# A change to a kernel

A Trainium2 kernel in Tile. Each change is traced through the code before it is run; then its result is given, and at the end why.

## The inputs

From the reference program:

~~~python
D_MODEL = 1024
BATCH = 1
SEQ = 256
DEPTH = 1
D_A = D_MODEL // 2
GMLP_GROUPS = 4
GMLP_CHUNK = 128
D_B = D_MODEL // 2
CONV_WIDTH = 31
HEAD_DIM = 64
N_HEADS = D_MODEL // 128
D_C = N_HEADS * HEAD_DIM
MOBA_BLOCK = 256
MOBA_TOPK = 3
Q_CHUNK = 128
N_BRANCH = 3
D_BRANCH = 512
W_IN_COLS = 3 * D_A + 3 * D_B + 4 * D_C + N_BRANCH * D_MODEL
ALPHA = (2 * DEPTH) ** 0.25
BETA = (8 * DEPTH) ** -0.25
LN_EPS = 1e-5
kernel_name = "hybrid_gmlp_conformer_moba_deepnorm"
_first_inputs = setup_inputs
_narrow_inputs = setup_inputs
_drawn_inputs = setup_inputs
def setup_inputs(seed: int = 0) -> dict:
    key = jax.random.key(seed)
    ks = jax.random.split(key, 16)
    f32 = jnp.float32
    cg_t = GMLP_CHUNK
    return {
        "x": jax.random.normal(ks[0], (BATCH, SEQ, D_MODEL), f32),
        "w_in": jax.random.normal(ks[1], (DEPTH, D_MODEL, W_IN_COLS), f32) * D_MODEL ** -0.5,
        "sg_w": jax.random.normal(ks[2], (DEPTH, GMLP_GROUPS, cg_t, cg_t), f32) * cg_t ** -0.5,
        "sg_b": 1.0 + 0.01 * jax.random.normal(ks[3], (DEPTH, GMLP_GROUPS, cg_t), f32),
        "v_ln_g": 1.0 + 0.02 * jax.random.normal(ks[4], (DEPTH, D_A), f32),
        "v_ln_b": 0.02 * jax.random.normal(ks[5], (DEPTH, D_A), f32),
        "conv_w": jax.random.normal(ks[6], (DEPTH, CONV_WIDTH, D_B), f32) * CONV_WIDTH ** -0.5,
        "conv_b": 0.02 * jax.random.normal(ks[7], (DEPTH, D_B), f32),
        "cv_ln_g": 1.0 + 0.02 * jax.random.normal(ks[8], (DEPTH, D_B), f32),
        "cv_ln_b": 0.02 * jax.random.normal(ks[9], (DEPTH, D_B), f32),
        "w_branch": jax.random.normal(ks[10], (DEPTH, N_BRANCH, D_BRANCH, D_MODEL), f32) * (D_BRANCH ** -0.5) * BETA,
        "w_out": jax.random.normal(ks[11], (DEPTH, D_MODEL, D_MODEL), f32) * (D_MODEL ** -0.5) * BETA,
        "ln_g": 1.0 + 0.02 * jax.random.normal(ks[12], (DEPTH, D_MODEL), f32),
        "ln_b": 0.02 * jax.random.normal(ks[13], (DEPTH, D_MODEL), f32),
    }
def setup_inputs(seed=0):
    import zlib
    import numpy as np
    out = dict(_first_inputs(seed))
    spreads = {}
    factors = {'sg_b': 8.0,
     'v_ln_g': 8.0,
     'v_ln_b': 8.0,
     'conv_b': 8.0,
     'cv_ln_g': 8.0,
     'cv_ln_b': 8.0,
     'ln_g': 2.886,
     'ln_b': 2.747}
    for name, (base, spread) in spreads.items():
        noise = np.random.default_rng([zlib.crc32(name.encode()), seed]).standard_normal(out[name].shape)
        drawn = base * np.exp(spread * noise) if base else spread * noise
        out[name] = jnp.asarray(drawn.astype(out[name].dtype))
    for name, factor in factors.items():
        out[name] = (out[name] * factor).astype(out[name].dtype)
    return out
def setup_inputs(seed=0):
    out = dict(_narrow_inputs(seed))
    wider = {'sg_b': 12.0,
     'v_ln_g': 9.47,
     'v_ln_b': 8.46,
     'cv_ln_g': 8.6,
     'cv_ln_b': 8.63,
     'ln_g': 3.24,
     'ln_b': 3.25}
    for name, times in wider.items():
        mean = out[name].mean()
        out[name] = (mean + times * (out[name] - mean)).astype(out[name].dtype)
    return out
def setup_inputs(seed=0):
    import zlib
    import numpy as np
    out = dict(_drawn_inputs(seed))
    spreads = {}
    factors = {}
    for name, (base, spread) in spreads.items():
        noise = np.random.default_rng([zlib.crc32(name.encode()), seed]).standard_normal(out[name].shape)
        drawn = base * np.exp(spread * noise) if base else spread * noise
        out[name] = jnp.asarray(drawn.astype(out[name].dtype))
    for name, factor in factors.items():
        out[name] = (out[name] * factor).astype(out[name].dtype)
    return out
~~~

## The kernel

This version passes the check below.

~~~python
from contextlib import ExitStack
import concourse.bass as bass
import concourse.tile as tile
from concourse import mybir
from concourse.masks import make_identity
from concourse._compat import with_exitstack
F32 = mybir.dt.float32
F32R = mybir.dt.float32r
BF16 = mybir.dt.bfloat16
AF = mybir.ActivationFunctionType
ALU = mybir.AluOpType
AX = mybir.AxisListType
P = 128
S = 256
D = 1024
KD = D // P
DA = 512
G = 4
H = 8
HD = 64
TAPS = 31
NCH = 4
EPS = 1e-5
ALPHA = 2.0 ** 0.25
BIG = 3.0e38
DIST = 384
WARM = 14
MIDDLE, LATE = slice(512, 704), slice(704, 1024)
CONV = 2
SPLITS = {2: 4, 3: 4, 38: 2, 39: 2, 40: 4, 41: 4}
A_U, A_V, A_G, B_VAL, B_GLU, B_G, C_Q, C_K, C_V, C_G, MERGE = [DA * i for i in range(11)]
PLAN = [
    ("tok", "a_v", A_V), ("ch", "b_glu", B_GLU), ("ch", "b_val", B_VAL), ("ch", "c_q", C_Q),
    ("ch", "c_k", C_K), ("tok", "c_v", C_V), ("tok", "a_u", A_U), ("tok", "a_g", A_G),
    ("ch", "c_g", C_G), ("ch", "b_g", B_G),
    ("tok", "m0a", MERGE), ("tok", "m0b", MERGE + 512), ("br", "br0", 0),
    ("tok", "m2a", MERGE + 2 * D), ("tok", "m2b", MERGE + 2 * D + 512), ("br", "br2", 2),
    ("tok", "m1a", MERGE + D), ("tok", "m1b", MERGE + D + 512), ("br", "br1", 1),
    ("out", "out", 0), ("out", "out", 512),
]
NW = 2 * len(PLAN)
def lay_out_weights(np, w_in, w_branch, w_out):
    parts = []
    for kind, _, c in PLAN:
        for half in range(2):
            if kind == "tok":
                a = w_in[512 * half:512 * (half + 1), c:c + 512].reshape(4, P, 1, 512)
            elif kind == "ch":
                a = w_in[:, c + 256 * half:c + 256 * (half + 1)].reshape(8, P, 2, P)
            elif kind == "br":
                a = w_branch[c][:, 512 * half:512 * (half + 1)].reshape(4, P, 1, 512)
            else:
                a = w_out[512 * half:512 * (half + 1), c:c + 512].reshape(4, P, 1, 512)
            parts.append(a.transpose(1, 2, 0, 3).reshape(P, 2048))
    return np.stack(parts)
@with_exitstack
def hybrid_kernel(ctx: ExitStack, tc: tile.TileContext, xt, x, wts, sgw, chan, rows, out):
    nc = tc.nc
    const = ctx.enter_context(tc.tile_pool(name="const", bufs=1))
    wp = ctx.enter_context(tc.tile_pool(name="wp", bufs=4))
    big = ctx.enter_context(tc.tile_pool(name="big", bufs=19))
    work = ctx.enter_context(tc.tile_pool(name="work", bufs=2))
    mm_ps = ctx.enter_context(tc.tile_pool(name="mm_ps", bufs=4, space=bass.MemoryType.PSUM))
    aux_ps = ctx.enter_context(tc.tile_pool(name="aux_ps", bufs=4, space=bass.MemoryType.PSUM))
    def one(shape, name, dt=F32):
        return const.tile(shape, dt, name=name)
    def four(shape, name, dt=F32):
        return big.tile([P, *shape], dt, name=name, tag="four")
    def steps(n, pieces):
        return [slice(n // pieces * i, n // pieces * (i + 1)) for i in range(pieces)]
    def split(hi, lo, src):
        nc.scalar.copy(hi, src)
        nc.vector.tensor_tensor(lo, src, hi.bitcast(F32), op=ALU.subtract)
    def mm3(o, s, m, start, stop):
        nc.tensor.matmul(o, s[0], m[0], start=start, stop=False)
        nc.tensor.matmul(o, s[0], m[1], start=False, stop=False)
        nc.tensor.matmul(o, s[1], m[0], start=False, stop=stop)
    xh = [four([4, S], f"xh{n}", F32R) for n in range(2)]
    xl = [four([4, S], f"xl{n}", F32R) for n in range(2)]
    raws, his, los = {}, {}, {}
    def load(i, pieces=1):
        raws[i] = wp.tile([P, 2048], F32, name="raw", bufs=3)
        for w in steps(2048, pieces):
            nc.sync.dma_start(raws[i][:, w], wts[i][:, w])
    def split_w(i, pieces=1):
        his[i] = wp.tile([P, 2048], F32R, name="hi")
        los[i] = wp.tile([P, 2048], F32R, name="lo")
        for w in steps(2048, pieces):
            split(his[i][:, w], los[i][:, w], raws[i][:, w])
    idle = one([P, S], "idle", BF16)
    nc.vector.memset(idle, 0.0)
    spare = aux_ps.tile([P, 512], F32, name="aux")
    for _ in range(WARM):
        nc.tensor.matmul(spare[:, 0:S], idle[:, 0:P], idle, start=True, stop=True)
    xr = [four([4, S], f"xr{n}") for n in range(2)]
    for i in range(2):
        raws[i] = wp.tile([P, 2048], F32, name="raw", bufs=3)
        his[i] = wp.tile([P, 2048], F32R, name="hi")
        los[i] = wp.tile([P, 2048], F32R, name="lo")
    for k in range(KD):
        q, kk = divmod(k, 4)
        w = slice(512 * kk, 512 * (kk + 1))
        nc.sync.dma_start(xr[q][:, kk], xt[:, k])
        for n in steps(512, 2 if k == 0 else 1):
            w = slice(512 * kk + n.start, 512 * kk + n.stop)
            nc.sync.dma_start(raws[q][:, w], wts[q][:, w])
    load(2, 2)
    for k in range(KD):
        q, kk = divmod(k, 4)
        w = slice(512 * kk, 512 * (kk + 1))
        with tc.manual_schedule(engines={mybir.EngineType.Activation, mybir.EngineType.DVE}):
            split(xh[q][:, kk], xl[q][:, kk], xr[q][:, kk])
            for n in steps(512, 2 if k == 0 else 1):
                w = slice(512 * kk + n.start, 512 * kk + n.stop)
                split(his[q][:, w], los[q][:, w], raws[q][:, w])
    load(3, 2)
    ident = one([P, P], "ident")
    make_identity(nc, ident)
    ch = one([P, NCH, TAPS + 4], "ch")
    sg_raw = one([P, G, P], "sg_raw")
    vec = four([2, DA], "vec")
    nc.sync.dma_start(vec.rearrange("p a d -> p (a d)"), rows[0:1024].partition_broadcast(P))
    vg, vb = vec[:, 0], vec[:, 1]
    nhalf = one([P, 2], "nhalf")
    nc.gpsimd.memset(nhalf, -0.5)
    ones = one([P, P], "ones")
    nc.gpsimd.memset(ones, 1.0 / DA)
    dist = one([P, DIST], "dist")
    nc.gpsimd.iota(dist[:, 0:P], pattern=[[-1, P]], base=0, channel_multiplier=1,
                   allow_small_or_imprecise_dtypes=True)
    nc.gpsimd.iota(dist[:, P:], pattern=[[-1, S]], base=P, channel_multiplier=1,
                   allow_small_or_imprecise_dtypes=True)
    nc.gpsimd.affine_select(out=dist[:, 0:P], in_=dist[:, 0:P], compare_op=ALU.is_ge, fill=BIG,
                            base=0, pattern=[[-1, P]], channel_multiplier=1)
    nc.gpsimd.affine_select(out=dist[:, P:], in_=dist[:, P:], compare_op=ALU.is_ge, fill=BIG,
                            base=P, pattern=[[-1, S]], channel_multiplier=1)
    glu = one([P, NCH, TAPS - 1 + S], "glu")
    nc.gpsimd.memset(glu[:, :, 0:TAPS - 1], 0.0)
    def more_loads():
        nc.sync.dma_start(ch, chan)
        nc.sync.dma_start(sg_raw, sgw)
        nc.gpsimd.affine_select(out=sg_raw, in_=sg_raw, compare_op=ALU.is_ge, fill=0.0, base=0,
                                pattern=[[0, G], [1, P]], channel_multiplier=-1)
    def rstd_of(var, name):
        n = var.shape[1]
        ve = work.tile([P, n], F32, name=name + "e")
        nc.vector.tensor_scalar(ve, var, EPS, None, op0=ALU.add)
        r = work.tile([P, n], F32, name=name)
        nc.gpsimd.tensor_tensor(r, ve, nhalf[:, 0:n], op=ALU.pow)
        return r
    def layer_norm_rows(dst, src, mean, rstd, g, b):
        nc.vector.scalar_tensor_tensor(dst, src, mean, g, op0=ALU.subtract, op1=ALU.mult)
        nc.vector.scalar_tensor_tensor(dst, dst, rstd, b, op0=ALU.mult, op1=ALU.add)
    def gemm_tok(i, cons, mid):
        pts = [mm_ps.tile([P, 512], F32, name="mm") for _ in range(2)]
        for k in range(KD):
            q, kk = divmod(k, 4)
            for n in steps(512, 2 if (i, k) == (0, 0) else 1):
                cols = slice(512 * kk + n.start, 512 * kk + n.stop)
                w = (his[i + q][:, cols], los[i + q][:, cols])
                for t in range(2):
                    mm3(pts[t][:, n], tuple(z[q][:, kk, P * t:P * (t + 1)] for z in (xh, xl)), w,
                        k == 0 and n.start == 0, k == KD - 1)
            if k == 3:
                mid()
        for t in range(2):
            cons(t, pts[t])
    def gemm_ch(i):
        pt = mm_ps.tile([P, 2, S], F32, name="mm")
        for c in range(2):
            for k in range(KD):
                cols = slice(P * (KD * c + k), P * (KD * c + k + 1))
                mm3(pt[:, c], (his[i][:, cols], los[i][:, cols]),
                    (xh[k // 4][:, k % 4], xl[k // 4][:, k % 4]), k == 0, k == KD - 1)
        return pt
    vn = four([2, DA], "vn")
    ya = four([2, DA], "ya")
    def use_a_v(t, pt):
        st = work.tile([P, 6], F32, name="st")
        nc.vector.bn_stats(st, pt)
        mv = work.tile([P, 2], F32, name="mv")
        nc.vector.bn_aggr(mv, st)
        r = rstd_of(mv[:, 1:2], "vr")
        layer_norm_rows(vn[:, t], pt, mv[:, 0:1], r, vg, vb)
    def spatial(t):
        pz = aux_ps.tile([P, G, P], F32, name="aux")
        for g in range(G):
            nc.tensor.matmul(pz[:, g], sg_raw[:, g], vn[:, t, P * g:P * (g + 1)], start=True, stop=True)
        nc.vector.tensor_tensor(ya[:, t].rearrange("p (g c) -> p g c", g=G), pz,
                                ch[:, :, TAPS + 3, None].to_broadcast([P, G, P]), op=ALU.add)
    sig = four([NCH, S], "sig")
    cv = four([NCH, S], "cv")
    def use_b_glu(h):
        def cons(pt):
            nc.scalar.activation(sig[:, 2 * h:2 * h + 2], pt, AF.Sigmoid)
        return cons
    def use_b_val(h):
        def cons(pt):
            nc.vector.tensor_tensor(glu[:, 2 * h:2 * h + 2, TAPS - 1:], pt, sig[:, 2 * h:2 * h + 2],
                                    op=ALU.mult)
        return cons
    def conv(j):
        for c in range(NCH):
            src = glu[:, c, j:j + S]
            w = ch[:, c, j:j + 1]
            if j == 0:
                nc.vector.tensor_scalar(cv[:, c], src, w, ch[:, c, TAPS:TAPS + 1], op0=ALU.mult,
                                        op1=ALU.add)
            else:
                nc.vector.scalar_tensor_tensor(cv[:, c], src, w, cv[:, c], op0=ALU.mult, op1=ALU.add)
    yh, yl = {}, {}
    gate_b, gate_c = four([NCH, S], "gate_b"), four([NCH, S], "gate_c")
    def new_y(n):
        yh[n], yl[n] = four([NCH, S], f"yh{n}", F32R), four([NCH, S], f"yl{n}", F32R)
    def over_channels(src, name):
        a = work.tile([P, 2, S], F32, name=name + "a", bufs=1)
        nc.gpsimd.tensor_tensor(a, src[:, 0:2], src[:, 2:4], op=ALU.add)
        b = work.tile([P, S], F32, name=name + "b", bufs=1)
        nc.gpsimd.tensor_tensor(b, a[:, 0], a[:, 1], op=ALU.add)
        return b
    sums = {}
    def conv_mean():
        sums[0] = over_channels(cv, "cs")
    def conv_centre():
        pm = aux_ps.tile([P, 512], F32, name="aux")
        nc.tensor.matmul(pm[:, 0:S], ones, sums[0], start=True, stop=True)
        nc.vector.tensor_tensor(cv, cv, pm[:, None, 0:S].to_broadcast([P, NCH, S]), op=ALU.subtract)
        sq = four([NCH, S], "sq")
        nc.scalar.activation(sq, cv, AF.Square)
        sums[1] = over_channels(sq, "cs")
    def conv_var():
        pv = aux_ps.tile([P, 512], F32, name="aux")
        for t in range(2):
            nc.tensor.matmul(pv[:, 2 * t:2 * t + 2], sums[1][:, P * t:P * (t + 1)], ones[:, 0:2],
                             start=True, stop=True)
        sums[2] = rstd_of(pv[:, 0:4:2], "br")
    def conv_scale():
        pr = aux_ps.tile([P, 512], F32, name="aux")
        for t in range(2):
            nc.tensor.transpose(pr[:, P * t:P * (t + 1)], sums[2][:, t:t + 1].to_broadcast([P, P]),
                                ident)
        nc.vector.tensor_tensor(cv, cv, pr[:, None, 0:S].to_broadcast([P, NCH, S]), op=ALU.mult)
    def conv_gate():
        for c in range(NCH):
            nc.scalar.activation(cv[:, c], cv[:, c], AF.Silu, bias=ch[:, c, TAPS + 2:TAPS + 3],
                                 scale=ch[:, c, TAPS + 1:TAPS + 2])
        y = four([NCH, S], "y1")
        nc.vector.tensor_tensor(y, cv, gate_b, op=ALU.mult)
        new_y(1)
        split(yh[1], yl[1], y)
    qs, kd = ([four([NCH, S], f"{n}{r}", F32R) for r in range(2)] for n in ("qs", "kd"))
    kl = four([NCH, S], "kl", F32R)
    own = (slice(0, HD), slice(HD, P))
    v = four([2, DA], "v")
    def use_q(h):
        def cons(pt):
            c = slice(2 * h, 2 * h + 2)
            for r in range(2):
                d, e = own[r], own[1 - r]
                nc.scalar.mul(qs[r][d, c], pt[d], HD ** -0.5)
                nc.vector.scalar_tensor_tensor(qs[r][e, c], pt[d], HD ** -0.5,
                                               qs[r][d, c].bitcast(F32), op0=ALU.mult,
                                               op1=ALU.subtract)
        return cons
    def use_k(h):
        def cons(pt):
            c = slice(2 * h, 2 * h + 2)
            for r in range(2):
                d, e = own[r], own[1 - r]
                split(kd[r][d, c], kl[d, c], pt[d])
                nc.scalar.copy(kd[r][e, c], pt[d])
        return cons
    def use_v(t, pt):
        nc.scalar.copy(v[:, t], pt)
    lg = [four([2, DIST], f"lg{j}") for j in range(H // 2)]
    nmax, tot, inv = (one([P, 2, H], n) for n in ("nmax", "tot", "inv"))
    parts = (slice(0, P), slice(P, DIST))
    def scores(j):
        pq = [aux_ps.tile([P, 512], F32, name="aux") for _ in range(2)]
        for r in range(2):
            d = own[r]
            for t in range(2):
                keys, ts = slice(0, P * (t + 1)), slice(P * t, P * (t + 1))
                nc.tensor.matmul(pq[r][:, parts[t]], qs[r][:, j, ts], kd[r][:, j, keys], start=True,
                                 stop=False)
                nc.tensor.matmul(pq[r][:, parts[t]], qs[r][d, j, ts], kl[d, j, keys], start=False,
                                 stop=True)
        for r in range(2):
            nc.vector.scalar_tensor_tensor(lg[j][:, r], dist, -(2.0 ** -(2 * j + r + 1.0)),
                                           pq[r][:, 0:DIST], op0=ALU.mult, op1=ALU.add)
    def softmax(j):
        hs = slice(2 * j, 2 * j + 2)
        for t in range(2):
            nc.vector.tensor_reduce(nmax[:, t, hs], lg[j][:, :, parts[t]], axis=AX.X, op=ALU.max,
                                    negate=True)
        for r in range(2):
            h = 2 * j + r
            for t in range(2):
                e = lg[j][:, r, parts[t]]
                nc.scalar.activation(e, e, AF.Exp, bias=nmax[:, t, h:h + 1],
                                     accum_out=tot[:, t, h:h + 1])
        nc.vector.reciprocal(inv[:, :, hs], tot[:, :, hs])
        for r in range(2):
            for t in range(2):
                e = lg[j][:, r, parts[t]]
                nc.scalar.mul(e, e, inv[:, t, 2 * j + r:2 * j + r + 1])
    att, turned = {}, {}
    def turn(j):
        for r in range(2):
            pt = aux_ps.tile([P, 512], F32, name="aux")
            for b in range(3):
                nc.tensor.transpose(pt[:, P * b:P * (b + 1)], lg[j][:, r, P * b:P * (b + 1)], ident)
            turned[r] = work.tile([P, DIST], F32, name="turned")
            nc.scalar.copy(turned[r], pt[:, 0:DIST])
    def values(j):
        if j % 2 == 0:
            att[j // 2] = aux_ps.tile([P, 2, S], F32, name="aux")
        for b, (keys, q) in enumerate(((0, slice(0, S)), (1, slice(P, S)))):
            for r in range(2):
                d = HD * (2 * j + r)
                w = turned[r][:, 0:S] if b == 0 else turned[r][:, S:]
                nc.tensor.matmul(att[j // 2][HD * r:HD * (r + 1), j % 2, q], v[:, keys, d:d + HD], w,
                                 start=b == 0, stop=b == 1)
        if j % 2 == 1:
            h = j // 2
            if h == 0:
                new_y(2)
            c = slice(2 * h, 2 * h + 2)
            y = work.tile([P, 2, S], F32, name="y")
            nc.vector.tensor_tensor(y, gate_c[:, c], att[h], op=ALU.mult)
            split(yh[2][:, c], yl[2][:, c], y)
    def use_a_u(t, pt):
        nc.vector.tensor_tensor(ya[:, t], ya[:, t], pt, op=ALU.mult)
    def use_a_g(t, pt):
        gate = work.tile([P, DA], F32, name="ga")
        nc.scalar.activation(gate, pt, AF.Silu)
        nc.vector.tensor_tensor(ya[:, t], ya[:, t], gate, op=ALU.mult)
    def turn_split(dst, t, src):
        pt = aux_ps.tile([P, NCH, P], F32, name="aux")
        for c in range(NCH):
            nc.tensor.transpose(pt[:, c], src[:, P * c:P * (c + 1)], ident)
        split(*(z[:, :, P * t:P * (t + 1)] for z in dst), pt)
    def turn_a(t):
        if t == 0:
            new_y(0)
        turn_split((yh[0], yl[0]), t, ya[:, t])
    def use_gate(gate):
        def for_half(h):
            return lambda pt: nc.scalar.activation(gate[:, 2 * h:2 * h + 2], pt, AF.Silu)
        return for_half
    gates, mixed, mth, mtl, xres, res = {}, {}, {}, {}, {}, {}
    def use_merge(n):
        def cons(t, pt):
            if t == 0:
                gates[n] = four([2, 512], "gate")
            nc.scalar.activation(gates[n][:, t], pt, AF.Sigmoid)
        return cons
    def branch(i, n):
        first, last = n == 0, n == 1
        for t in range(2):
            for half in range(2):
                pt = mm_ps.tile([P, 512], F32, name="mm")
                for c in range(NCH):
                    a = tuple(z[n][:, c, P * t:P * (t + 1)] for z in (yh, yl))
                    cols = slice(512 * c, 512 * (c + 1))
                    mm3(pt, a, (his[i + half][:, cols], los[i + half][:, cols]), c == 0, c == NCH - 1)
                if first and half == 0:
                    mixed[t] = four([D], f"mixed{t}")
                m, g = mixed[t][:, 512 * half:512 * (half + 1)], gates[half][:, t]
                if first:
                    nc.vector.tensor_tensor(m, g, pt, op=ALU.mult)
                else:
                    nc.vector.tensor_tensor(g, g, pt, op=ALU.mult)
                    nc.vector.tensor_tensor(m, m, g, op=ALU.add)
                if last and (t, half) != (0, 0):
                    turn_mixed(*((0, 0) if t == 0 else (half, 1 - half)))
    def turn_mixed(t, half):
        if t == 0:
            mth[half], mtl[half] = (four([NCH, S], f"mt{w}{half}", F32R) for w in "hl")
        turn_split((mth[half], mtl[half]), t, mixed[t][:, 512 * half:512 * (half + 1)])
    fin = one([P, 2, 4, 6], "fin")
    fvec = {}
    def late_loads():
        for t in range(2):
            xres[t] = four([D], f"xres{t}")
            nc.sync.dma_start(xres[t], x[P * t:P * (t + 1)])
        for n in range(2):
            fvec[n] = four([D], f"fvec{n}")
            r0 = 1024 + D * n
            nc.sync.dma_start(fvec[n], rows[r0:r0 + D].partition_broadcast(P))
    def out_part(i, t, c0, cols, n):
        pt = mm_ps.tile([P, 512], F32, name="mm")
        for k in range(KD):
            q, kk = divmod(k, 4)
            w0 = 512 * kk + c0 % 512
            w = (his[i + q][:, w0:w0 + cols], los[i + q][:, w0:w0 + cols])
            mm3(pt[:, 0:cols], tuple(z[q][:, kk, P * t:P * (t + 1)] for z in (mth, mtl)), w, k == 0,
                k == KD - 1)
        if c0 == 0:
            res[t] = four([D], f"res{t}")
        r = res[t][:, c0:c0 + cols]
        nc.vector.scalar_tensor_tensor(r, xres[t][:, c0:c0 + cols], ALPHA, pt[:, 0:cols],
                                       op0=ALU.mult, op1=ALU.add)
        nc.vector.bn_stats(fin[:, t, n], r)
    def finish(t, n):
        r = res[t]
        mv = work.tile([P, 2], F32, name="mv")
        nc.vector.bn_aggr(mv, fin[:, t, 0:n].rearrange("p a b -> p (a b)"))
        mean, rs = mv[:, 0:1], rstd_of(mv[:, 1:2], "vr")
        minus = work.tile([P, 1], F32, name="minus")
        nc.vector.tensor_scalar(minus, mean, -1.0, None, op0=ALU.mult)
        g, b = fvec[0], fvec[1]
        c = LATE
        nc.scalar.activation(r[:, c], r[:, c], AF.Identity, bias=minus)
        nc.gpsimd.tensor_tensor(r[:, c], r[:, c], g[:, c], op=ALU.mult)
        for c in (slice(0, MIDDLE.start), MIDDLE):
            nc.vector.scalar_tensor_tensor(r[:, c], r[:, c], mean, g[:, c], op0=ALU.subtract,
                                           op1=ALU.mult)
        c = MIDDLE
        nc.scalar.mul(r[:, c], r[:, c], rs)
        nc.gpsimd.tensor_tensor(r[:, c], r[:, c], b[:, c], op=ALU.add)
        for c in (slice(0, MIDDLE.start), LATE):
            nc.vector.scalar_tensor_tensor(r[:, c], r[:, c], rs, b[:, c], op0=ALU.mult, op1=ALU.add)
        nc.sync.dma_start(out[P * t:P * (t + 1), 0:MIDDLE.start], r[:, 0:MIDDLE.start])
        nc.scalar.dma_start(out[P * t:P * (t + 1), MIDDLE.start:], r[:, MIDDLE.start:])
    def output(i):
        out_part(i, 0, 0, 512, 0)
        turn_mixed(1, 1)
        out_part(i + 2, 0, 512, 512, 1)
        finish(0, 2)
        out_part(i, 1, 0, 512, 0)
        out_part(i + 2, 1, 512, 256, 1)
        out_part(i + 2, 1, 768, 256, 2)
        finish(1, 3)
    taps = iter(range(TAPS))
    def convs(n):
        for _, j in zip(range(n), taps):
            conv(j)
    def at(f, *args):
        return lambda: f(*args)
    AFTER = {
        "b_glu": ([more_loads], []),
        "b_val": ([at(spatial, 0)], [at(spatial, 1)]),
        "c_v": ([at(scores, 0), at(scores, 1), at(softmax, 0), at(softmax, 1)],
                [at(scores, 2), at(scores, 3), at(softmax, 2), at(softmax, 3)]),
        "a_g": ([], []),
        "c_g": ([at(turn, 0)], [at(turn_a, 0), at(values, 0), at(turn, 1)]),
        "b_g": ([at(turn_a, 1), at(values, 1), at(turn, 2)], [at(values, 2), at(turn, 3)]),
        "m0a": ([at(values, 3)], []),
        "m2a": ([conv_mean], []), "m2b": ([conv_centre], [conv_var]),
        "br2": ([], [conv_scale, conv_gate]),
        "m1b": ([], [late_loads]),
    }
    USE = {"a_v": use_a_v, "b_glu": use_b_glu, "b_val": use_b_val, "c_q": use_q, "c_k": use_k,
           "c_v": use_v, "a_u": use_a_u, "a_g": use_a_g, "c_g": use_gate(gate_c),
           "b_g": use_gate(gate_b)}
    def prefetch(i):
        if 3 < i + 3 < NW:
            load(i + 3)
        if i + 2 < NW:
            split_w(i + 2, SPLITS.get(i + 2, 1))
    for b, (kind, name, c) in enumerate(PLAN):
        i = 2 * b
        def after(half):
            for f in AFTER.get(name, ((), ()))[half]:
                f()
            if b >= 3:
                convs(CONV)
        if kind == "ch":
            for h in range(2):
                prefetch(i + h)
                USE[name](h)(gemm_ch(i + h))
                after(h)
        else:
            prefetch(i)
            prefetch(i + 1)
            if kind == "tok":
                gemm_tok(i, USE[name] if name in USE else use_merge("ab".index(name[2])), at(after, 0))
            elif kind == "br":
                branch(i, c)
            elif c:
                output(i - 2)
            after(1)
def kernel(**inputs):
    import numpy as _np
    import concourse.bacc as _bacc
    import concourse.tile as _tile
    from concourse import mybir as _mybir
    from concourse.bass_utils import run_bass_kernel_spmd as _run
    a = {k: _np.asarray(v) for k, v in inputs.items()}
    x = a["x"].reshape(S, D)
    chan = _np.concatenate([a["conv_w"][0], a["conv_b"], a["cv_ln_g"], a["cv_ln_b"],
                            a["sg_b"].reshape(1, DA)], axis=0)
    arrays = {
        "xt": x.T.reshape(KD, P, S).transpose(1, 0, 2),
        "x": x,
        "wts": lay_out_weights(_np, a["w_in"][0], a["w_branch"][0], a["w_out"][0]),
        "sgw": a["sg_w"][0].transpose(2, 0, 1),
        "chan": chan.reshape(TAPS + 4, NCH, P).transpose(2, 1, 0),
        "rows": _np.concatenate([a["v_ln_g"][0], a["v_ln_b"][0], a["ln_g"][0], a["ln_b"][0]]),
    }
    arrays = {f"in_{k}_dram": _np.ascontiguousarray(v) for k, v in arrays.items()}
    nc = _bacc.Bacc("TRN2", target_bir_lowering=False, num_devices=1)
    args = [nc.dram_tensor(k, v.shape, _mybir.dt.from_np(v.dtype), kind="ExternalInput").ap()
            for k, v in arrays.items()]
    out = nc.dram_tensor("out_0_dram", (S, D), F32, kind="ExternalOutput").ap()
    with _tile.TileContext(nc, schedule_with_timeline_sim=True) as tc:
        hybrid_kernel(tc, *args, out)
    r = _run(nc, [arrays], core_ids=[0])
    return r.results[0]["out_0_dram"].reshape(1, S, D)
~~~

## The check

Each version is built for the chip and then run in the instruction-level simulator with its race detector on. The run must end, and the outputs must be finite and agree with the reference within bounds. A version can fail by a data race, a semaphore race, a deadlock, NaN or inf, wrong values, a read of memory that it has not written, or a refusal by the build. The simulator fills memory that was never written with NaN and refuses most reads of bytes that still belong to an earlier tile. Tile gives a tile its slot at its first write; tiles of one tag take their slots in the order in which the code first writes them, while other ready work may be reordered; a deadlock over slots is found when the kernel is built. The race detector takes semaphore waits and drains, with what follows from them, as order. Queue order serves between TensorE's matmuls and transposes, except in the row-tile case below; on another engine it does not order a compute instruction's write after an earlier compute instruction's read, whatever the distance. It also counts as data races, when nothing orders them, two engines on one PSUM bank and 32-partition quadrant, reads included; two matmuls from different row tiles of one tiling mode into one bank and quadrant; and two Pool instructions in which different Q7 cores both read or both write the same 16 partitions, the cores being counted from each operand's start partition. A wait on an engine's compute instruction covers its earlier compute instructions. Most reads of SBUF or PSUM bytes last written under another tensor's name are refused, padding included.

## Change 1, to the kernel above

~~~diff
--- before.py
+++ after.py
@@ -26,12 +26,12 @@
 DIST = 384
 WARM = 14
 MIDDLE, LATE = slice(512, 704), slice(704, 1024)
-CONV = 2
+CONV = 3
 SPLITS = {2: 4, 3: 4, 38: 2, 39: 2, 40: 4, 41: 4}
 A_U, A_V, A_G, B_VAL, B_GLU, B_G, C_Q, C_K, C_V, C_G, MERGE = [DA * i for i in range(11)]
 PLAN = [
-    ("tok", "a_v", A_V), ("ch", "b_glu", B_GLU), ("ch", "b_val", B_VAL), ("ch", "c_q", C_Q),
-    ("ch", "c_k", C_K), ("tok", "c_v", C_V), ("tok", "a_u", A_U), ("tok", "a_g", A_G),
+    ("tok", "a_v", A_V), ("ch", "c_q", C_Q), ("ch", "c_k", C_K), ("ch", "b_glu", B_GLU),
+    ("ch", "b_val", B_VAL), ("tok", "c_v", C_V), ("tok", "a_u", A_U), ("tok", "a_g", A_G),
     ("ch", "c_g", C_G), ("ch", "b_g", B_G),
     ("tok", "m0a", MERGE), ("tok", "m0b", MERGE + 512), ("br", "br0", 0),
     ("tok", "m2a", MERGE + 2 * D), ("tok", "m2b", MERGE + 2 * D + 512), ("br", "br2", 2),
@@ -439,10 +439,10 @@
     def at(f, *args):
         return lambda: f(*args)
     AFTER = {
-        "b_glu": ([more_loads], []),
-        "b_val": ([at(spatial, 0)], [at(spatial, 1)]),
-        "c_v": ([at(scores, 0), at(scores, 1), at(softmax, 0), at(softmax, 1)],
-                [at(scores, 2), at(scores, 3), at(softmax, 2), at(softmax, 3)]),
+        "c_q": ([more_loads], []),
+        "b_glu": ([], [at(scores, 0), at(scores, 1), at(softmax, 0), at(softmax, 1)]),
+        "b_val": ([at(scores, 2), at(scores, 3), at(softmax, 2), at(softmax, 3)], []),
+        "c_v": ([at(spatial, 0)], [at(spatial, 1)]),
         "a_g": ([], []),
         "c_g": ([at(turn, 0)], [at(turn_a, 0), at(values, 0), at(turn, 1)]),
         "b_g": ([at(turn_a, 1), at(values, 1), at(turn, 2)], [at(values, 2), at(turn, 3)]),
@@ -464,7 +464,7 @@
         def after(half):
             for f in AFTER.get(name, ((), ()))[half]:
                 f()
-            if b >= 3:
+            if b >= 4:
                 convs(CONV)
         if kind == "ch":
             for h in range(2):
~~~

### Trace

1. The diff, in order.
 - `CONV = 3`: three taps per `after` call instead of two. This touches `cv`, `glu`, `ch` and the iterator `taps`.
 - `PLAN`: new indices are a_v 0, c_q 1, c_k 2, b_glu 3, b_val 4, c_v 5, with a_u onward unchanged. Weight indices `i = 2 * b` move, and the order of first writes in tag "four" changes.
 - `AFTER`: `more_loads` goes to the first half of c_q. Scores and softmax 0 and 1 go after the second half of b_glu, and 2 and 3 after the first half of b_val. `spatial` goes to c_v. These touch `aux_ps` tag "aux", `lg`, `ya` and `nmax`/`tot`/`inv`.
 - `if b >= 4:` moves the start of the taps from b = 3 to b = 4.

2. Weights. `lay_out_weights` iterates the same `PLAN`, so the array follows the new order. Is any index tied to an old position? `SPLITS` keys 2 and 3 are the second plan entry, still a "ch" kind; only the number of pieces depends on them. 38 to 41 lie in the unchanged tail. Each `split_w` writes all 2048 columns whatever the pieces. The preload of `raws[0]` and `raws[1]` is a_v as before. Nothing is wrong there.

3. `more_loads` at b = 1, half 0. Who reads `ch` and `sg_raw`? `ch` is read by `conv` from b = 4, by `spatial` at b = 5 and by `conv_gate` later. After `more_loads`, whose in-place `affine_select` reads it too, `sg_raw` is read only by `spatial` at b = 5. All follow the DMA and the `affine_select` in the code, so the writer precedes each reader.

4. Scores ahead of c_v. `scores(0)` reads `qs[r][:, 0]`, `kd[r][:, 0]`, `kl[d, 0]` and `dist`. c_q (b = 1) and c_k (b = 2) write both halves: h = 0 writes chunks 0:2, h = 1 writes 2:4. For `qs[0]`, partitions 0:64 come from `nc.scalar.mul` and 64:128 from `scalar_tensor_tensor`; `kd[0]` gets both halves too. `scores(3)` at b = 4 reads chunk 3, written by then. `dist` is filled in the prologue. `v` is first read in `values(0)` at b = 8, and `use_v` writes it at b = 5. These inputs are complete.

5. `spatial(0)` now runs as `mid()` of c_v, inside the k loop while two "mm" tiles are open. It takes an "aux" tile, so another bank from another pool, and its `vn[:, 0]` is complete since b = 0. Its result `ya[:, 0]` is multiplied in `use_a_u` at b = 6, after `spatial(1)` at the end of b = 5. Order of use holds.

6. Slots of tag "four", 19 of them. First writes in the new order: xr0, xr1, xh0, xl0, xh1, xl1, vec (7), vn (8), qs0, qs1 (10), kd0, kl, kd1 (13), sig (14), lg0, lg1 (16), lg2, lg3 (18), cv (19), ya (20), v (21). At the twentieth, `xr0`, `xr1` and `vec` have no later readers (`vec` ends with `use_a_v`), so three slots can be free; `qs`, `kd` and `kl` end at `scores(3)`, and `sig` at the second half of b_val. No release waits on a later first write. By the end of c_v about 11 remain live (four x parts, four lg, cv, ya, v). Does anything later hold more? gate_c, yh0/yl0, yh2/yl2 and gate_b bring it to 17 with nothing else released, and `ya` leaves after `turn_a(1)`. No cycle over slots is visible.

7. "aux" has 4 slots. Each `scores` takes two tiles, read by the two `scalar_tensor_tensor` calls just after. `spatial` takes one, read at once by the `tensor_tensor`. Nothing keeps an aux tile across these calls before `values(0)`, so the pool rotates.

8. Tap count. From b = 4, each entry gives two `after` calls of 3 taps: 6 after b = 4, 12 after 5, 18 after 6, 24 after 7, 30 after 8, and tap 30 in b = 9. `conv_mean` is at m2a, b = 13. All 31 taps finish in time; `zip(range(n), taps)` takes from the range first, so no tap is dropped.

9. Does the first tap come late enough? In the former plan b_val was b = 2 and the guard `b >= 3`, so both halves of `glu` were traced first. Now b_val is b = 4 and the guard is `b >= 4`, so b_val's own calls pass. For a "ch" entry the loop is `prefetch(i + h)`, `USE[name](h)(gemm_ch(i + h))`, `after(h)`.
 - h = 0: `use_b_val(0)` writes `glu[:, 0:2, 30:]`. Then `after(0)` runs scores/softmax 2 and 3 and `convs(3)`, i.e. `conv(0)`, `conv(1)`, `conv(2)`.
 - Each has `for c in range(NCH)`, with `src = glu[:, c, j:j + S]`. At j = 0, c = 0 and 1 read columns 0:256, zero-filled or written. At c = 2 they are columns 0:256 of chunk 2: 0:30 come from the memset, 30:256 from nobody. c = 3 is the same.
 - h = 1: `use_b_val(1)` writes `glu[:, 2:4, 30:]` only after those three taps.

10. Could scheduling rescue it? Dependencies follow code order: the h = 1 write is a write after the read by taps 0 to 2, so it has to wait for them. The reads cannot see it on any schedule. Is there another writer? `glu` comes from `one(...)` in the `const` pool with one buffer of its own; only the memset of `0:TAPS - 1` and `use_b_val` write it. So `nc.vector.tensor_scalar(cv[:, 2], src, ...)` at j = 0 reads 226 columns never written, filled with NaN. Tap 30 reads columns 30:286, all written by then, but `cv` chunks 2 and 3 already carry the damage.

11. Weighing. The early tap reads are certain on every schedule and first met at `conv(0)`, c = 2. No build refusal, slot cycle or unordered pair was found before it. The class is a read of unwritten memory, though NaN might be reported instead. The forecast is that the run stops on the unwritten part of `glu`.

Verdict before the run: it reads memory that it has not written, or goes out of bounds (chance of passing: 3 in 100).

### Result

The version read memory that it had not written, or went out of bounds.

~~~text
RuntimeError: Attempt to read data for sbuf tensor glu_205 (id: 28) accessed memory that's partially uninitialized
~~~

## Trying a fix

Step 9 found it. The message's `glu_205` is `glu`; "partially uninitialized" fits columns 30:256 of chunks 2 and 3, which `conv(0)` reads after `use_b_val(0)` but before `use_b_val(1)`. The faulty line is `if b >= 4:`; the taps must start after half 1 of entry 4.

~~~diff
--- before.py
+++ after.py
@@ -465,5 +465,5 @@
             for f in AFTER.get(name, ((), ()))[half]:
                 f()
-            if b >= 4:
+            if (b, half) >= (4, 1):
                 convs(CONV)
         if kind == "ch":
~~~

Both `use_b_val` calls and the memset now precede `conv(0)`, so each tap reads written columns. The counts become 3 after entry 4, then 9, 15, 21, 27, and tap 30 in entry 9, ahead of `conv_mean` at 13. `cv` stays the nineteenth tile of tag "four". The reordered scores and `spatial` carry the remaining risk, since the first run may have stopped before showing a fault there; none appears in the code. Chance of passing: 91 in 100.

The patched version passed the check.

The run confirms the moved start of the taps, in the simulator; the patched version was not run on a chip. The patch cures the fault: all of `glu` is now written ahead of tap 0, and the reordering stays. It gives up only the three taps between the halves of b_val. By the code, the guard `b >= 5` would also start the taps late enough: 30 taps by the end of b = 9, the last in b = 10, still before `conv_mean`.

## Why change 1 failed

The deciding rule is the code's own order of write and read: Tile keeps a write behind an earlier traced read of the same bytes, so a consumer traced too early never sees it. Before the change b_val stood at b = 2 and the guard was `b >= 3`, so both halves came first. A chip would be harmed too (not run): taps 0 to 2 of chunks 2 and 3 would sum leftover SBUF bytes.

The trace in hindsight. The forecast was right, by the real cause; steps 9 and 10 decided it, and both hold. The 31 taps of the failing plan would be complete in b = 9, as step 8 counted. The first writes in step 6 recount to 21, and its live tiles to 11 and then 17. Step 6 closed with "No cycle over slots is visible"; the failing build reached the simulator, and the patched version passed, which settles that doubt for 19 slots. Step 11 left open how the fault would be reported; the message settles it as a read of uninitialized data.

To carry over. When a plan of stages is reordered and a stage-number guard starts a consumer, compare the guard with the producer's new index, and check whether the consumer runs after each half of the producer while reading all of its chunks.
